# A change to a kernel

A Trainium2 kernel in Tile. Each change is traced through the code before it is run; then its result is given, and at the end why.

## The inputs

From the reference program:

~~~python
D_MODEL = 1024
BATCH = 1
SEQ = 1024
DEPTH = 2
N_MIXERS = 2
CONV_WIDTH = 3
HEAD_DIM = 64
N_Q_HEADS = D_MODEL // HEAD_DIM
N_KV_HEADS = 4
GROUP = N_Q_HEADS // N_KV_HEADS
WINDOW = 128
BLOCK = 128
D_FF = ((8 * D_MODEL // 3 + 255) // 256) * 256
QKV_WIDTH = (N_Q_HEADS + 2 * N_KV_HEADS) * HEAD_DIM
N_CONV_LAYERS = (DEPTH + 1) // 2
N_ATTN_LAYERS = DEPTH // 2
EPS = 1e-6
kernel_name = "hybrid_shortconv_swa_sink_alibi_swiglu"
_drawn_inputs = setup_inputs
def setup_inputs(seed: int = 0) -> dict:
    key = jax.random.key(seed)
    ks = jax.random.split(key, 14)
    f32 = jnp.float32
    d = D_MODEL
    def w(k, shape, fan_in):
        return jax.random.normal(k, shape, f32) * (fan_in ** -0.5)
    return {
        "x": jax.random.normal(ks[0], (BATCH, SEQ, d), f32),
        "conv_w_in": w(ks[1], (N_CONV_LAYERS, d, 3 * d), d),
        "conv_w": w(ks[2], (N_CONV_LAYERS, CONV_WIDTH, d), CONV_WIDTH),
        "conv_w_out": w(ks[3], (N_CONV_LAYERS, d, d), d),
        "attn_w_qkv": w(ks[4], (N_ATTN_LAYERS, d, QKV_WIDTH), d),
        "attn_q_gain": 1.0 + 0.05 * jax.random.normal(ks[5], (N_ATTN_LAYERS, HEAD_DIM), f32),
        "attn_k_gain": 1.0 + 0.05 * jax.random.normal(ks[6], (N_ATTN_LAYERS, HEAD_DIM), f32),
        "attn_sinks": 0.5 * jax.random.normal(ks[7], (N_ATTN_LAYERS, N_Q_HEADS), f32),
        "attn_w_o": w(ks[8], (N_ATTN_LAYERS, N_Q_HEADS * HEAD_DIM, d), N_Q_HEADS * HEAD_DIM),
        "norm_mixer": 1.0 + 0.05 * jax.random.normal(ks[9], (DEPTH, d), f32),
        "norm_ffn": 1.0 + 0.05 * jax.random.normal(ks[10], (DEPTH, d), f32),
        "ffn_w_gate_up": w(ks[11], (DEPTH, d, 2 * D_FF), d),
        "ffn_w_down": w(ks[12], (DEPTH, D_FF, d), D_FF),
    }
def setup_inputs(seed=0):
    import zlib
    import numpy as np
    out = dict(_drawn_inputs(seed))
    spreads = {}
    factors = {'attn_q_gain': 6.288, 'attn_k_gain': 6.275, 'attn_sinks': 200.0}
    for name, (base, spread) in spreads.items():
        noise = np.random.default_rng([zlib.crc32(name.encode()), seed]).standard_normal(out[name].shape)
        drawn = base * np.exp(spread * noise) if base else spread * noise
        out[name] = __import__('jax').numpy.asarray(drawn.astype(out[name].dtype))
    for name, factor in factors.items():
        out[name] = (out[name] * factor).astype(out[name].dtype)
    return out
~~~

## The kernel

This version passes the check below. Parts that the changes do not touch are left out, as marked.

~~~python
import heapq
from collections import deque
from contextlib import ExitStack
from types import SimpleNamespace
import concourse.bass as bass
import concourse.tile as tile
from concourse import mybir
from concourse._compat import with_exitstack
F32 = mybir.dt.float32
F32R = mybir.dt.float32r
AF = mybir.ActivationFunctionType
ALU = mybir.AluOpType
P = 128
D = 1024
T = 1024
NK = D // P
NB = T // P
HD = 64
NH = 16
DFF = 2816
NF = DFF // P
NCONV = 3
EPS = 1e-6
MASKED = -1e30
NKV = 4
# ... lines 26 to 28 left out
C_GAIN = 0
C_CONV = C_GAIN + 4 * NK
C_SINK = C_CONV + NCONV * NK
C_QG = C_SINK + NK
C_KG = C_QG + 1
C_INVS = C_KG + 1
C_NEGS = C_INVS + NH
C_ONES = C_NEGS + NK
# ... lines 37 to 39 left out
SUB = P // 2
KEYS = 3 * SUB
C_END = C_DIST + KEYS
LAG = 12
# ... lines 44 to 47 left out
REST = 2
# ... lines 49 to 51 left out
GROUP = 4
HALF = T // 2
RING = 8
PAIRS = NF // 2
# ... lines 56 to 59 left out
def trunk_kernel(ctx: ExitStack, tc: tile.TileContext, xT, small, w_in, w_out, w_qk, w_q, w_v, w_o, w_gu, w_dn, out):
# ... lines 61 to 65 left out
    def slot(tag, shape=(P, D), dtype=F32, bufs=1):
        uid[0] += 1
        return sb.tile(list(shape), dtype, tag=tag, name=f"{tag}_{uid[0]}", bufs=bufs)
    def pair_slot(tag):
        return slot(tag, (P, 2, D), F32R)
    def bank(tag):
        uid[0] += 1
        return pm.tile([P, 512], F32, tag=tag, name=f"{tag}_{uid[0]}", bufs=4 if tag == "acc" else 1)
    def plain(ap):
        return ap.bitcast(F32)
# ... lines 76 to 86 left out
        def load(self, src, k0, n):
            c = slice(k0 * P, (k0 + n) * P)
            nc.sync.dma_start(self.raw[:, c].rearrange("p (k c) -> p k c", c=P), src)
# ... lines 90 to 105 left out
    def load_w(src, n, hi_eng=act, lo_eng=dve):
        w = Weights()
        w.load(src, 0, n)
        w.split(0, n, hi_eng, lo_eng)
        return w
    SPARE = ("P0", "P1")
    class Acc:
        def __init__(self, tags=("acc", "acc")):
            self.parts = [(bank(tags[h]), slice(h * 512, h * 512 + 512)) for h in (0, 1)]
        def half(self, h):
            return self.parts[h][0]
    def product_step(ps, w, xs, k, first, last):
        wh = w.hi[:, k * P : (k + 1) * P]
        wl = w.lo[:, k * P : (k + 1) * P]
# ... lines 120 to 128 left out
    def product(ps, w, operands, n=None):
        n = n or len(operands)
        for k in range(n):
            yield from product_step(ps, w, operands[k], k, k == 0, k == n - 1)
    def run(gen):
        for _ in gen:
            pass
    def times(out_t, ps, in1):
        for src, c in ps.parts:
            dve.tensor_tensor(out_t[:, c], src, in1[:, c], ALU.mult)
    cst = slot("cst", (P, C_END))
# ... lines 140 to 143 left out
        slot(tag, bufs=2)
# ... lines 145 to 148 left out
    X = [slot(f"X{k}") for k in range(NK)]
    ident = cst[:, C_ID : C_ID + P]
    ones = cst[:, C_ONES : C_ONES + 1]
    half = cst[:, C_HALF : C_HALF + 2]
    dist = cst[:, C_DIST : C_DIST + KEYS]
    state = {}
    def finish_x(stage, m, first, hi_eng=act, ss_eng=pool, parts=1):
# ... lines 156 to 158 left out
        xs = pair_slot(f"XS{m}")
# ... lines 160 to 174 left out
            ss_eng.tensor_tensor(state["ss"], state["ss"], sq, ALU.add)
# ... lines 176 to 178 left out
        act.activation(y, t, AF.Exp, scale=-0.5)
# ... lines 180 to 192 left out
    def token_mean(h, m):
        ps = bank("P3")
        ss = state["ss", h]
# ... lines 196 to 198 left out
    def token_r_rows():
        ss = state["ss"]
        one = slot("s0", (P, P), F32R)
        dve.memset(plain(one), 1.0)
        hi, lo = slot("G3", dtype=F32R), slot("G4", dtype=F32R)
        m, t, rb = slot("G2"), slot("G5"), slot("G0")
        for h in range(2):
# ... lines 206 to 213 left out
            act.activation(rb[:, c], t[:, c], AF.Exp, scale=-0.5)
            dve.tensor_tensor(t[:, c], rb[:, c], rb[:, c], ALU.mult)
            dve.scalar_tensor_tensor(t[:, c], t[:, c], -0.5, m[:, c], ALU.mult, ALU.mult)
            dve.scalar_tensor_tensor(rb[:, c], t[:, c], 1.5, rb[:, c], ALU.add, ALU.mult)
        return rb
    def add_x(m, ps):
        for src, c in ps.parts:
            dve.tensor_tensor(X[m][:, c], src, X[m][:, c], ALU.add)
    def residual_tile(src, operands, m):
        w = load_w(src, len(operands))
        ps = Acc()
        yield from product(ps, w, operands)
        add_x(m, ps)
# ... lines 227 to 233 stand in the diff
        wc1 = Weights(("G9", "G10", "G8"))
        def load_b(k, n):
            wb.load_pairs(w_in[0], k, n)
# ... lines 237 to 240 left out
        def load_x(k, c=slice(0, D)):
            nc.sync.dma_start(X[k][:, c], xT[k * P : (k + 1) * P, c])
        act.preload_act_table_set("natural_log_exp_and_others")
        zero = slot("s1", (P, 512), F32R)
        dve.memset(plain(zero), 0.0)
        ps = bank("P3")
        for _ in range(WARM):
# ... lines 248 to 270 left out
        xs = [state["xs"][k] for k in range(NK)]
# ... lines 272 to 275 left out
        line = Line()
        at = line.at
        line.end = -2 * 18 * MM
# ... lines 279 to 281 left out
        rows = [None, None]
# ... lines 283 to 336 left out
            def copy(i):
                if not it:
                    it["x"] = slot(tag)
                act.copy(it["x"][:, halves[i]], ps.half(i))
# ... lines 341 to 343 left out
        def scale(h, m):
            c = halves[h]
            g = cst[:, C_GAIN + m : C_GAIN + m + 1]
            dve.scalar_tensor_tensor(X[m][:, c], X[m][:, c], g, rows[h], ALU.mult, ALU.mult)
# ... lines 348 to 350 left out
        def part(p, odd, h):
            return lambda: X[2 * p + odd][:, halves[h]]
# ... lines 353 to 386 left out
        for _ in range(3 * NK):
            line.work(2, next, c1)
        keep("c1", ps_c1, "G9", line.end + 0.05)
        Y = {}
# ... lines 391 to 394 left out
            def first():
                if h == 0:
                    Y[j] = slot(f"X{j}")
                act.activation(Y[j][:, c], u_of()[:, c], AF.Copy, scale=w[2])
# ... lines 399 to 439 left out
                def f():
                    units[u, "sa"] = slot(sa_tags[u])
                    act.copy(sa(0), get())
# ... lines 443 to 453 left out
                def f():
                    units[u, "s3"] = slot(f"s{u % 2}", (P, HALF))
                    act.copy(s3(), get())
# ... lines 457 to 539 left out
            def load():
                R[name] = slot(tag)
                nc.sync.dma_start(R[name], kept[name])
# ... lines 543 to 572 left out
        C_OF = {0: (0, 0), 1: (0, 0), 2: (0, 1), 3: (1, 1), 4: (1, 0), 5: (1, 1), 6: (0, 1)}
# ... lines 574 to 587 left out
        def lead_in(done):
# ... lines 589 to 636 left out
            first = {}
# ... lines 638 to 645 left out
            for k in range(1, KINDS):
# ... lines 647 to 656 left out
                if k == 4:
                    begin1 = line.end
            return begin1, line.end, s + 34.7
        channel_mixer(
# ... lines 661 to 664 left out
            raw_tags=("XS0",),
            extra_tags=("XS6", "XS7"),
            keep_tags=None,
# ... lines 668 to 673 stand in the diff
                ("XS4", "XS5"),
                ("A0", "A1"),
                ("XS6", "XS7"),
                ("A2", "A3"),
                ("A4", "A5"),
# ... lines 679 to 681 left out
    q_ops = tc.dram_tile((4, 4, P, D), F32, name="q_ops")
    xres = [tc.dram_tile((P, T), F32, name=f"xres{m}") for m in range(NK)]
    first_sums = [tc.dram_tile((4, GROUP, P, 5 * P), F32, name=f"s1_{l}") for l in range(2)]
    down_sums = [[tc.dram_tile((4, P, (PAIRS + 1) * P), F32, name=f"s2_{l}_{u}") for u in range(GROUP)] for l in range(2)]
    hidden = [[tc.dram_tile((KINDS, 2, P, HALF), F32, name=f"h_{l}_{i}") for i in range(SLOTS)] for l in range(2)]
    lo_half, hi_half = slice(0, HALF), slice(HALF, T)
    class Line:
# ... lines 689 to 693 left out
        def at(self, t, f, *args):
            self.n += 1
            heapq.heappush(self.heap, (t, self.n, f, args))
        def work(self, n, f, *args):
            self.parts.append((self.end, f, args))
            self.end += n * MM
        def until(self, t):
            while self.heap and self.heap[0][0] <= t + 1e-6:
                _, _, f, args = heapq.heappop(self.heap)
                f(*args)
        def run(self):
            for t, f, args in self.parts:
                self.until(t)
                f(*args)
            self.until(1e9)
# ... lines 709 to 733 left out
        for i, (to, of) in enumerate(((0, 2), (2, 3), (3, 0), (1, 3))):
# ... lines 735 to 745 left out
    def sums_in_place(it, i=0, n=2):
        raw = it["raw"]
# ... lines 748 to 757 left out
    def split_steps(out_hi, out_lo, raw, lo_eng=dve):
# ... lines 759 to 762 left out
    def split_steps_of_minus(out_hi, out_lo, raw, lo_eng=dve):
# ... lines 764 to 767 left out
    def scheme(line, ring_tags, before=None):
        at = line.at
# ... lines 770 to 787 left out
        raws = before.raws if before else {"n": 0}
# ... lines 789 to 793 left out
        def split_granule(it, raw_of, n, room, t, lo_eng=dve):
# ... lines 795 to 798 left out
                it["steps"] = split_steps(w[:, 0, 0 : n * P], w[:, 1, 0 : n * P], raw, lo_eng)
# ... lines 800 to 814 left out
        def ring_granule(n, ops_of, j, bank_of, start, stop, src=None, raw_of=None, room=None, split=True, lo_eng=dve, lead=LEAD):
# ... lines 816 to 832 left out
        return SimpleNamespace(
# ... lines 834 to 836 left out
            raws=raws,
# ... lines 838 to 844 left out
    def operands_of(line, slots):
        B = {k: [] for k in range(KINDS)}
        def put(k, p, src, t, lo_eng=dve, minus=False):
            it = {}
            split = split_steps_of_minus if minus else split_steps
            def hi():
                if not B[k]:
                    B[k] = [slot(tag, (P, 2, 2, HALF), F32R) for tag in slots[k]]
                o = B[k][p // 2][:, p % 2]
                it["steps"] = split(o[:, 0, :], o[:, 1, :], src(), lo_eng)
                it["steps"][0]()
# ... lines 856 to 862 stand in the diff
            at(t, f)
        n_op = len(operands)
        tail = n_op * 3 * MM
        unit = 12 * MM
        tools = scheme(line, [f"G{(3 + i) % RING}" for i in range(RING)], before)
# ... lines 868 to 871 left out
        def tail_weights(h, m, t):
            it = {}
            c = slice(0, n_op * P)
            if keep_tags is None:
                def load():
                    it["w"] = Weights()
                    it["w"].load(src_of(m), 0, n_op)
                def hi():
                    it["w"].alloc()
                    it["steps"] = split_steps(it["w"].hi[:, c], it["w"].lo[:, c], it["w"].raw[:, c])
                    it["steps"][0]()
# ... lines 883 to 888 left out
            elif h == 0:
                def load():
                    raw = slot("WR", (P, n_op * P), bufs=2)
                    nc.sync.dma_start(raw.rearrange("p (k c) -> p k c", c=P), src_of(m))
                    it["raw"] = raw
# ... lines 894 to 916 left out
        def tail_item(h, m, k0=0):
# ... lines 918 to 944 left out
            at(t + 1.6, lambda: dve.tensor_tensor(state[name], state[name], units["sq", h, m], ALU.add))
# ... lines 946 to 950 left out
            def mean():
                v["ps"] = bank("P3")
                ss = state["ss", h]
                for b in range(4):
                    pe.matmul(v["ps"][:, b : b + 1], ss[:, b * P : (b + 1) * P], ones, start=True, stop=True)
            def guess():
                v["m"] = slot("hr_m", (P, NB, 2), bufs=2)[:, 0:4, 0]
                v["r"] = slot("hr_t", (P, NB, 2), bufs=2)[:, 0:4, 0]
                dve.tensor_scalar(v["m"], v["ps"][:, 0:4], 1.0 / D, EPS, ALU.mult, ALU.add)
                rsqrt(v["r"], v["m"], (P, 4))
            def turn():
                units["rows", h] = bank("P2")
                for b in range(4):
                    row = v["r"][:, b : b + 1].to_broadcast([P, P])
                    pe.transpose(units["rows", h][:, b * P : (b + 1) * P], row, ident)
# ... lines 966 to 969 left out
        def scale(h, m):
            c = slice(h * HALF, h * HALF + HALF)
            g0 = C_GAIN + (1 if layer == 0 else 3) * NK
            g = cst[:, g0 + m : g0 + m + 1]
            dve.scalar_tensor_tensor(X[m][:, c], X[m][:, c], g, units["rows", h], ALU.mult, ALU.mult)
# ... lines 975 to 1016 left out
        for odd in (0, 1):
# ... lines 1018 to 1108 left out
                def f():
                    units[u, "sa"] = slot(f"G{8 + u % 4}", (P, 2, HALF))
                    act.copy(sa(0), get())
# ... lines 1112 to 1124 left out
                def f():
                    units[u, "s3"] = X[2 * u - 4][:, lo_half] if u in (2, 3) else slot(f"s{u}", (P, HALF))
                    act.copy(units[u, "s3"], get())
# ... lines 1128 to 1133 left out
                def f():
                    H[u] = slot(("X4", "X6", "X1", "X3")[u % 4])
                    product_hi()
# ... lines 1137 to 1139 left out
                def f():
                    tag = f"s{u % 2}" if u not in (2, 3) else "X0" if u == 2 else "X2"
                    units[u, "s3"] = slot(tag, (P, HALF))
                    act.copy(units[u, "s3"], get())
# ... lines 1144 to 1149 left out
                def f():
                    if not other:
                        H[u] = slot(("X4", "X6", "X1", "X3")[u % 4])
                    dve.scalar_tensor_tensor(H[u][:, lo_half], get(), -1.0, sa(0), ALU.mult, ALU.mult)
# ... lines 1154 to 1166 left out
                    def f():
                        tt["a"], tt["b"] = slot("X5", (P, 2, HALF)), slot("X7", (P, 2, HALF))
                        he = H[u - 1]
                        dve.tensor_tensor(tt["b"][:, 1], he[:, hi_half], he[:, lo_half], ALU.subtract)
                        dve.tensor_tensor(tt["a"][:, 0], tt["b"][:, 1], H[u][:, hi_half], ALU.subtract)
# ... lines 1172 to 1211 left out
        xs = {}
        def next_operand(m, h, t):
            c = slice(h * HALF, h * HALF + HALF)
            def hi():
                g = cst[:, C_GAIN + next_stage * NK + m : C_GAIN + next_stage * NK + m + 1]
                if m not in xs:
                    xs[m] = pair_slot(f"XS{m}")
                act.activation(xs[m][:, 0, c], X[m][:, c], AF.Copy, scale=g)
            def lo():
                g = cst[:, C_GAIN + next_stage * NK + m : C_GAIN + next_stage * NK + m + 1]
                dve.scalar_tensor_tensor(xs[m][:, 1, c], X[m][:, c], g, plain(xs[m][:, 0, c]), ALU.mult, ALU.subtract)
            at(t, hi)
            at(t + 0.9, lo)
        def down_product(u, k, granules):
            m1, m2 = 2 * u, 2 * u + 1
# ... lines 1227 to 1237 left out
            t = line.end
            m, h = {0: (m1, 0), 1: (m1, 0), 2: (m1, 1), 3: (m2, 1), 4: (m2, 0), 5: (m2, 1), 6: (m1, 1)}[k]
            c = slice(h * HALF, h * HALF + HALF)
# ... lines 1241 to 1243 left out
                return
            if next_stage is None:
                at(t + 0.8, lambda: nc.sync.dma_start(out[m * P : (m + 1) * P, c], X[m][:, c]))
# ... lines 1247 to 1253 stand in the diff
                else:
                    units["sq", k, u] = sq
            at(t + 0.8, square)
            if not first:
                at(t + 1.6, lambda: dve.tensor_tensor(state["ss", h], state["ss", h], units["sq", k, u], ALU.add))
            if k == 6:
                next_operand(m, h, t + 0.85)
        steady = lambda u, k: unit_product(u, k, {1: "P1", 5: "P0", 6: "P0"}.get(k, "acc"), True)
        steady_begins = line.end
        steady(GROUP, 0)
        steady(GROUP, 1)
        begin = line.end + 7 * (NF - GROUP) * unit - 2 * unit
# ... lines 1266 to 1281 left out
        for m in range(GROUP):
            dst = [down_sums[layer][m][i][:, 0 : PAIRS * P] for i in range(4)]
            parts = [w_dn[layer, 2 * m + r][:, c] for r in (0, 1) for c in (0, 1)]
# ... lines 1285 to 1297 left out
        def load_hidden(k, i, t, t_split):
            n = min(2, PAIRS - 2 * i)
            it = {}
            def load():
                it["tag"] = staging.popleft()
                it["raw"] = slot(it["tag"], (P, 2, HALF))[:, 0:n]
                nc.sync.dma_start(it["raw"], hidden[layer][i][k, 0:n].rearrange("j p c -> p j c"))
            def hi():
                o = HB[k][i] = slot(slots2[k][i], (P, 2, 2, HALF), F32R)
                split = split_steps_of_minus if k in (4, 6) else split_steps
                it["steps"] = split(o[:, 0:n, 0, :], o[:, 0:n, 1, :], it["raw"])
                it["steps"][0]()
            def lo():
                it["steps"][1]()
                staging.append(it["tag"])
# ... lines 1313 to 1324 left out
        for m, d in ((0, 1.0), (2, 1.5), (1, 2.0), (3, 2.5), (4, 17.0), (6, 20.0), (5, 22.0), (7, 22.5)):
            at(begin + d, load_x, m)
# ... lines 1327 to 1329 left out
        assert abs(line.end - begin - GROUP * down) < 1e-3
        for k in range(1, KINDS):
            if k == KINDS - 1 and next_stage is not None:
                t = line.end
                for i, (m, h) in enumerate([(m, 0) for m in range(NK)] + [(m, 1) for m in range(1, NK, 2)]):
# ... lines 1335 to 1357 stand in the diff
                pe.matmul(st[:, o : o + 2], sq[:, b * P : (b + 1) * P], half, start=True, stop=True)
        def head_mean(st):
            m = slot("hr_m", (P, NB, 2), bufs=2)
            dve.scalar_tensor_tensor(
# ... lines 1362 to 1368 stand in the diff
            return m
        def head_log(m):
            y = slot("hr_y", (P, NB, 2), bufs=3)
            act.activation(y, m, AF.Ln)
            return y
        def head_guess(y, inv):
            act.activation(y, y, AF.Exp, scale=-0.5)
            t = slot("hr_t", (P, NB, 2), bufs=2)
            dve.tensor_tensor(t, y, y, ALU.mult)
            if inv is not None:
                dve.tensor_tensor(y, y, inv.unsqueeze(1).to_broadcast([P, NB, 2]), ALU.mult)
            return t
# ... lines 1381 to 1413 stand in the diff
                if i % 2 == 0:
                    pb = bank("acc")
# ... lines 1416 to 1445 stand in the diff
        def turn_blocks(pb, wide):
            for b in range(4):
                t = slice(b * P, (b + 1) * P)
                pe.transpose(pb[:, t], wide[:, t], ident)
        def scale_rows(raw, wide, q, pb):
# ... lines 1451 to 1477 stand in the diff
        least = {}
        S = {}
        PT = {}
        PV = {}
        def keep_q(i, acc, raw=None, side=None, later=0):
            t = {"raw": raw, "both": side}
            def copy(h):
                if t["raw"] is None:
                    t["raw"] = slot("G7")
                src, c = acc.parts[h]
                act.copy(t["raw"][:, c], src)
# ... lines 1489 to 1499 left out
            def mean():
                t["m"] = head_mean(t["st"])
                t["y"] = head_log(t["m"])
            def guess():
                t["t"] = head_guess(t["y"], cst[:, C_INVS + 2 * i : C_INVS + 2 * i + 2])
# ... lines 1505 to 1655 left out
            def scale():
                c = slice(k * 2 * P, (k + 1) * 2 * P)
                o = O[p, h][:, :, c].rearrange("p e (s q) -> p s e q", q=SUB)
                dve.tensor_tensor(o, o, it["ps"].rearrange("p (s e q) -> p s e q", s=4, q=SUB), ALU.mult)
# ... lines 1660 to 1675 left out
        NU = len(units)
        pos = {"n": -LAG, "step": 0, "free": "P1", "piece": 0}
# ... lines 1678 to 1687 left out
        def step(work, full=True):
# ... lines 1689 to 1712 left out
        def split_o(i, tag, d):
            o_split[i] = pair_slot(tag)
            for h in (0, 1):
                hi, lo = split_o_half(i, h, pool)
                plan(d + h, hi)
                plan(d + h + 0.5, lo)
        def split_o_half(i, h, lo_eng):
            hi, lo = (o_split[i][:, j, h * HALF : h * HALF + HALF] for j in (0, 1))
            raw = lambda: O[i // 2, h][:, i % 2, :]
            return (
# ... lines 1723 to 1769 stand in the diff
            plan(-0.5 if pos["piece"] == 0 else 0, f)
# ... lines 1771 to 1777 stand in the diff
            even_raw = {}
            last_raw = {}
            banks = {}
            loads = [(k, p) for _, k in seq if k in STREAMED for p in range(NK // 2)]
            ring = [xs[2 * p][:, :, hi_half] for p in range(NK // 2)] + [spare]
            first_rooms = {}
            used = {"n": 0}
            def room(n):
                if n < 5:
                    return ring[n]
                if n < 8:
                    if n not in first_rooms:
                        first_rooms[n] = slot(("G10", "G11", "G9")[n - 5], (P, 2, HALF), F32R)
# ... lines 1791 to 1797 left out
            def after_use(n):
                if n < 5:
                    load_operand(n + 8)
                elif n >= 8:
                    load_operand(n + 5)
            def load_granule(j):
                if j < len(seq):
# ... lines 1805 to 1807 left out
                    nc.sync.dma_start(raws[:, j % 2], src)
                elif j == len(seq):
                    nc.sync.dma_start(raws[:, j % 2].rearrange("p (k c) -> p k c", c=P), w_o[0][:, 0 : len(early), :])
# ... lines 1811 to 1817 stand in the diff
                if not last_raw:
                    both = slot("XS7", (P, 2, D))
                    last_raw[0] = both[:, 0], both[:, 1]
                return last_raw[0]
            def finish(u, k):
                ps = banks[u, {0: "a", 1: "b", 2: "a", 3: "a", 4: "d", 5: "e", 6: "e"}[k]]
                if not even_raw:
                    even_raw[0] = slot("G7")
# ... lines 1826 to 1847 stand in the diff
                    return xs[2 * p][:, :, lo_half]
                if k in (1, 6):
                    return xs[2 * p + 1][:, :, halves_of[k == 6]]
                return room(used["n"])
            def work():
                n = 0
                for j, (u, k) in enumerate(seq):
# ... lines 1855 to 1858 left out
                    if (u, name) not in banks:
                        banks[u, name] = bank("acc")
                    ps, g = banks[u, name], grans[j % 2]
                    for p in range(NK // 2):
                        x = operand(k, p)
                        c = slice(p * P, (p + 1) * P)
                        begin, end = k in (0, 1, 4, 5) and p == 0, p == NK // 2 - 1
                        for i, (w, b) in enumerate(((0, 0), (0, 1), (1, 0))):
# ... lines 1867 to 1874 left out
                            if last and end:
                                finish(u, k)
                            if n % 7 in (2, 4, 5, 0):
                                yield
            w_last = SimpleNamespace(hi=grans[len(seq) % 2][:, 0], lo=grans[len(seq) % 2][:, 1])
            return SimpleNamespace(
                work=work, load_granule=load_granule, split_granule=split_granule, load_operand=load_operand, odd_raw=odd_raw, w_last=w_last
# ... lines 1882 to 1889 stand in the diff
            pairs.load_operand(4)
            for n in (5, 6):
                pairs.load_operand(n)
            acc = Acc()
            work = product(acc, w, xs)
            for k in range(NK):
                step(work)
# ... lines 1897 to 1900 left out
            run(work)
            pairs.load_operand(7)
            keep_q(1, acc, pairs.odd_raw)
            work = pairs.work()
# ... lines 1905 to 1913 left out
            first_w = {}
            for m in range(NK):
                acc = Acc()
                work = product(acc, w, o_split, len(early))
                for k in range(len(early)):
                    if m + 1 < NK and k == 0:
                        w_next = Weights()
                        w_next.load(w_o[m + 1][:, 0 : len(early), :], 0, len(early))
                    if todo and pos["n"] >= 2 * NB * (todo[0] // 2 + 1) + 8:
                        split_o(todo.pop(0), free.pop(0), 0)
                    if m == NK - 1 and k == 0:
                        for t, tag in ((NK - 2, "XS0"), (NK - 1, "XS2")):
                            o_split[t] = pair_slot(tag)
                            for i, f in enumerate(split_o_half(t, 0, dve)):
                                plan(0.5 + i, f)
                        for t, tag in enumerate(("WH", "WL")):
                            raw = slot("WR", (P, len(late) * P), bufs=2)
                            nc.sync.dma_start(raw.rearrange("p (k c) -> p k c", c=P), w_o[t][:, len(early) :, :])
# ... lines 1932 to 1938 stand in the diff
                plan(0, lambda m=m, acc=acc: add_x(m, acc))
                w = w_next
            assert pos["n"] == NU + 3 and not todo
            while agenda:
                planned_early()
                planned()
        begin_with = []
        for e in (0, 1):
            wide, rows, scale = divisions[NK // 2 - 1, 1, e]
            hi, lo = split_o_half(NK - 2 + e, 1, dve)
            begin_with += [(0.0 + 2.7 * e, wide), (2.6 + 2.5 * e, rows), (2.6 + 2.5 * e, scale), (6.5 + 1.2 * e, hi), (7.5 + 1.2 * e, lo)]
        channel_mixer(
# ... lines 1951 to 1954 left out
            begin_with=begin_with,
            first_w=first_w,
            raw_tags=("A1", "A0"),
            extra_tags=("A5", "A0"),
            keep_tags=("WH", "WL", "A2", "A3", "A4"),
            slots=(
# ... lines 1961 to 1963 left out
                ("XS0", "XS2"),
                ("A5", "A0"),
                ("A3", "A4"),
# ... lines 1967 to 1974 stand in the diff
    return np.ascontiguousarray(w.reshape(k, P, m, P).transpose(2, 1, 0, 3))
def _pair_tiles(w):
    import numpy as np
# ... lines 1978 to 2007 left out
    rows = np.arange(NH * HD).reshape(NH, HD)
# ... lines 2009 to 2011 left out
    wv = qkv[:, NH * HD + 256 :]
# ... lines 2013 to 2017 left out
        "w_qk": _tiles(qk),
# ... lines 2019 to 2025 left out
def kernel(**inputs):
# ... lines 2027 to 2031 left out
    args = [
        nc.dram_tensor(f"in_{n}", arrays[n].shape, mybir.dt.from_np(arrays[n].dtype), kind="ExternalInput").ap()
        for n in _NAMES
    ]
    args.append(nc.dram_tensor("out_0", (D, T), F32, kind="ExternalOutput").ap())
# ... lines 2037 to 2040 left out
~~~

## The check

Each version is built for the chip and then run in the instruction-level simulator with its race detector on. The run must end, and the outputs must be finite and agree with the reference within bounds. A version can fail by a data race, a semaphore race, a deadlock, NaN or inf, wrong values, a read of memory that it has not written, or a refusal by the build. The simulator fills memory that was never written with NaN and refuses most reads of bytes that still belong to an earlier tile. Tile gives a tile its slot at its first write; tiles of one tag take their slots in the order in which the code first writes them, while other ready work may be reordered; a deadlock over slots is found when the kernel is built.

## Change 1, to the kernel above

~~~diff
--- before.py
+++ after.py
@@ -227,7 +227,7 @@
     def issue_behind(op, other, reason):
         info = mybir.DependencyInfo(mybir.DependencyClass.NoSync, mybir.DependencyReason.DATA)
         tc.add_manual_dep(op.ins, other.ins.name, info, reason=reason)
-    def conv_layer():
+    def conv_layer(follow):
         xs = {}
         ps_b, ps_x, ps_c = Acc(), Acc(), Acc(SPARE)
         wb, wx, wc = Weights(), Weights(), Weights(("G8", "G6", "G7"))
@@ -668,6 +668,7 @@
             line=line,
             lead_in=lead_in,
             before=tools,
+            follow=follow,
             slots=(
                 ("XS0", "XS1"),
                 ("XS2", "XS3"),
@@ -856,7 +857,7 @@
             line.at(t, hi)
             line.at(t + 0.9, lambda: it["steps"][1]())
         return B, put
-    def channel_mixer(layer, next_stage, src_of, operands, raw_tags, extra_tags, keep_tags, slots, begin_with=(), first_w=None, line=None, lead_in=None, before=None):
+    def channel_mixer(layer, next_stage, src_of, operands, raw_tags, extra_tags, keep_tags, slots, begin_with=(), first_w=None, line=None, lead_in=None, before=None, follow=None):
         line = line or Line()
         at = line.at
         for t, f in begin_with:
@@ -1247,7 +1248,10 @@
                 return
             first = (k, u) in ((1, 0), (5, 0))
             def square():
-                sq = slot(f"s{h}", (P, HALF)) if first else slot("WL", (P, HALF), bufs=2)
+                if first or k == 6:
+                    sq = slot(f"s{h}" if first else f"G{8 + u % 2}", (P, HALF))
+                else:
+                    sq = slot("WL", (P, HALF), bufs=2)
                 act.activation(sq, X[m][:, c], AF.Square)
                 if first:
                     state["ss", h] = sq
@@ -1335,23 +1339,26 @@
                     next_operand(m, h, t + 0.5 + 2.0 * i)
             for u in range(GROUP):
                 down_product(u, k, [0, 1, 2])
+        if follow:
+            state["xs"] = xs
+            follow(line)
         E = mybir.EngineType
         with tc.manual_schedule(engines={E.PE, E.Activation, E.DVE, E.Pool, E.SP}):
             line.run()
-        if next_stage is not None:
-            state["xs"] = xs
     def after_silu(op):
         issue_behind(op, state["silu"], "of use to the attention layer only")
     def attention_layer():
-        xs = [state["xs"][k] for k in range(NK)]
+        line = yield
+        at = line.at
+        begin = line.end
+        xs = state["xs"]
         sinks = cst[:, C_SINK : C_SINK + NK]
-        sinks_op = dve.tensor_scalar(sinks, sinks, -1.0, None, ALU.mult)
         qkg = cst[:, C_QG : C_QG + 1]
-        qkg_op = dve.scalar_tensor_tensor(
-            qkg, qkg, 1.0 / HD**0.5, cst[:, C_KG : C_KG + 1], ALU.mult, ALU.mult
-        )
-        after_silu(sinks_op)
-        after_silu(qkg_op)
+        minus_gain = slot("minus_gain", (P, NK))
+        def constants():
+            dve.tensor_scalar(sinks, sinks, -1.0, None, ALU.mult)
+            dve.scalar_tensor_tensor(qkg, qkg, 1.0 / HD**0.5, cst[:, C_KG : C_KG + 1], ALU.mult, ALU.mult)
+            dve.tensor_scalar(minus_gain, cst[:, C_GAIN + 2 * NK : C_GAIN + 3 * NK], -1.0, None, ALU.mult)
         def head_stats(st, sq, b0, n):
             for b in range(n):
                 o = 2 * (b0 + b)
@@ -1362,7 +1369,7 @@
                 m,
                 st[:, 0 : 2 * NB].rearrange("p (b h) -> p b h", h=2),
                 1.0 / HD,
-                eps_r.unsqueeze(2).to_broadcast([P, NB, 2]),
+                it["eps"].unsqueeze(2).to_broadcast([P, NB, 2]),
                 ALU.mult,
                 ALU.add,
             )
@@ -1381,33 +1388,42 @@
         def head_newton(y, t, m):
             dve.scalar_tensor_tensor(t, t, -0.5, m, ALU.mult, ALU.mult)
             dve.scalar_tensor_tensor(y, t, 1.5, y, ALU.add, ALU.mult)
-        def head_r(m):
-            y = head_log(m)
-            head_newton(y, head_guess(y, None), m)
-            return y
+        it = {}
         v = []
-        minus_gain = slot("minus_gain", (P, NK))
-        dve.tensor_scalar(minus_gain, cst[:, C_GAIN + 2 * NK : C_GAIN + 3 * NK], -1.0, None, ALU.mult)
-        def operand_sums(p, tags):
-            tiles = [slot(tag, (P, 2, 2, HALF), F32R) for tag in tags]
-            t1, t2, t3, t4 = (a[:, i] for a in tiles for i in (0, 1))
-            raw = lambda t: plain(t[:, 1])
+        def operand_sums(p, tags, t):
+            s = {}
             even, odd = 2 * p, 2 * p + 1
             ge, go = (cst[:, C_GAIN + 2 * NK + m : C_GAIN + 2 * NK + m + 1] for m in (even, odd))
             mo = minus_gain[:, odd : odd + 1]
-            b12 = plain(t4[:, 0])
-            act.activation(b12, X[even][:, hi_half], AF.Copy, scale=ge)
-            dve.scalar_tensor_tensor(raw(t1), X[even][:, lo_half], ge, b12, ALU.mult, ALU.subtract)
-            dve.scalar_tensor_tensor(raw(t2), X[odd][:, hi_half], mo, raw(t1), ALU.mult, ALU.subtract)
-            dve.scalar_tensor_tensor(raw(t3), X[odd][:, hi_half], go, b12, ALU.mult, ALU.subtract)
-            dve.scalar_tensor_tensor(raw(t4), X[odd][:, lo_half], mo, raw(t2), ALU.mult, ALU.subtract)
-            for t in (t1, t2, t3, t4):
-                act.copy(t[:, 0], raw(t))
-                dve.tensor_tensor(t[:, 1], raw(t), plain(t[:, 0]), ALU.subtract)
-            for i, a in enumerate(tiles):
-                nc.gpsimd.dma_start(
-                    q_ops[p, 2 * i : 2 * i + 2].rearrange("k p c -> p k c"), plain(a).rearrange("p k j c -> p k (j c)")
-                )
+            def first():
+                s["tiles"] = [slot(tag, (P, 2, 2, HALF), F32R) for tag in tags]
+                s["t"] = [a[:, i] for a in s["tiles"] for i in (0, 1)]
+                s["raw"] = [plain(x[:, 1]) for x in s["t"]]
+                s["b12"] = plain(s["t"][3][:, 0])
+                act.activation(s["b12"], X[even][:, hi_half], AF.Copy, scale=ge)
+            def sum_(i):
+                raw = s["raw"]
+                of, g, less = (
+                    (X[even][:, lo_half], ge, s["b12"]),
+                    (X[odd][:, hi_half], mo, raw[0]),
+                    (X[odd][:, hi_half], go, s["b12"]),
+                    (X[odd][:, lo_half], mo, raw[1]),
+                )[i]
+                dve.scalar_tensor_tensor(raw[i], of, g, less, ALU.mult, ALU.subtract)
+            def hi(i):
+                act.copy(s["t"][i][:, 0], s["raw"][i])
+            def lo(i):
+                dve.tensor_tensor(s["t"][i][:, 1], s["raw"][i], plain(s["t"][i][:, 0]), ALU.subtract)
+            def store(i):
+                dst = q_ops[p, 2 * i : 2 * i + 2].rearrange("k p c -> p k c")
+                nc.gpsimd.dma_start(dst, plain(s["tiles"][i]).rearrange("p k j c -> p k (j c)"))
+            at(t, first)
+            for n, i in enumerate((0, 2, 1, 3)):
+                at(t + 0.7 + 0.7 * n, sum_, i)
+                at(t + 1.45 + 0.7 * n, hi, i)
+                at(t + 3.5 + 0.7 * n, lo, i)
+            for i in (0, 1):
+                at(t + 6.4, store, i)
         def project_v(q):
             ps = []
             for i in range(4):
@@ -1416,30 +1432,23 @@
                 ps.append(pb[:, (i % 2) * 256 : (i % 2) * 256 + 256])
                 t = slice((4 * q + i) * P, (4 * q + i + 1) * P)
                 for k in range(NK):
-                    wh, wl = wv[k // 4]
+                    wh, wl = it["wv"][k // 4]
                     c = slice((k % 4) * 256, (k % 4) * 256 + 256)
                     pe.matmul(ps[i], xs[k][:, 0, t], wh[:, c], start=k == 0, stop=False)
                     pe.matmul(ps[i], xs[k][:, 0, t], wl[:, c], start=False, stop=False)
                     pe.matmul(ps[i], xs[k][:, 1, t], wh[:, c], start=False, stop=k == NK - 1)
             return ps
-        def keep_v(q, ps):
-            for i in range(4):
-                rb = r[:, 4 * q + i : 4 * q + i + 1]
+        def keep_v(q, i):
+            if True:
+                if i == 0:
+                    v.append(slot(f"A{4 + q}", (P, 4, NKV, 2, HD), F32R))
+                ps = it["v", q]
+                rb = it["r"][:, 4 * q + i : 4 * q + i + 1]
                 hi, lo = v[q][:, i, :, 0, :], v[q][:, i, :, 1, :]
                 src = ps[i].rearrange("p (g d) -> p g d", d=HD)
                 act.activation(hi, src, AF.Copy, scale=rb)
                 dve.scalar_tensor_tensor(lo, src, rb, plain(hi), ALU.mult, ALU.subtract)
         kz = {}
-        def project_k(g):
-            ps = Acc()
-            w_k[g].split(0, NK, act, dve)
-            run(product(ps, w_k[g], xs))
-            raw = slot(f"G{3 + g}")
-            sq = slot(f"G{g}")
-            for src, c in ps.parts:
-                act.activation(raw[:, c], src, AF.Copy, scale=qkg)
-                act.activation(sq[:, c], src, AF.Square)
-            return raw, sq
         def spread(eng, wide, y):
             copy = act.copy if eng is act else eng.tensor_copy
             copy(wide.rearrange("p (b h d) -> p b h d", b=4, h=2), y.unsqueeze(3).to_broadcast([P, 4, 2, HD]))
@@ -1451,27 +1460,148 @@
             turn_blocks(pb, wide)
             c = slice(q * 512, q * 512 + 512)
             dve.tensor_tensor(raw[:, c], raw[:, c], pb, ALU.mult)
-        def keep_k(g, raw, y):
-            wide = slot(f"G{5 + g}")
-            for q in range(2):
-                w = wide[:, q * 512 : q * 512 + 512]
-                spread(act, w, y[:, 4 * q : 4 * q + 4, :])
-                scale_rows(raw, w, q, bank(("P0", "P1")[q]))
-            hi, lo = pair_slot(f"A{2 * g}"), pair_slot(f"A{2 * g + 1}")
-            for e in range(2):
-                rows = slice(e * HD, (e + 1) * HD)
-                rest = slice((1 - e) * HD, (2 - e) * HD)
-                act.copy(hi[rows, e, :], raw[rows, :])
-                dve.tensor_copy(hi[rest, e, :], raw[rows, :])
-                dve.tensor_tensor(lo[rows, e, :], raw[rows, :], plain(hi[rows, e, :]), ALU.subtract)
-                dve.tensor_tensor(lo[rest, e, :], raw[rows, :], plain(hi[rows, e, :]), ALU.subtract)
-            kz[g] = (hi, lo)
-        g2 = slot("G2")
-        s_bufs = [slot("s0", (P, 2, 2 * P))]
-        s_bufs += [g2[:, h * 512 : h * 512 + 512].rearrange("p (e c) -> p e c", e=2) for h in (0, 1)]
-        for s in s_bufs:
-            after_silu(pool.memset(s[:, 0, KEYS:], 0.0))
-            after_silu(pool.memset(s[:, 1, 0:SUB], 0.0))
+        s_bufs = []
+        def score_buffers():
+            g2 = slot("G2")
+            s_bufs.append(slot("s0", (P, 2, 2 * P)))
+            s_bufs.extend(g2[:, h * 512 : h * 512 + 512].rearrange("p (e c) -> p e c", e=2) for h in (0, 1))
+            for s in s_bufs:
+                pool.memset(s[:, 0, KEYS:], 0.0)
+                pool.memset(s[:, 1, 0:SUB], 0.0)
+        def keys_and_values():
+            def load(name, src, n, t):
+                def f():
+                    it[name] = Weights()
+                    nc.sync.dma_start(it[name].raw.rearrange("p (k c) -> p k c", k=n), src)
+                at(t, f)
+            def split(name, t, t_lo, hi_eng, lo_eng):
+                def hi():
+                    w = it[name]
+                    w.alloc()
+                    act.copy(w.hi, w.raw) if hi_eng is act else hi_eng.tensor_copy(w.hi, w.raw)
+                def lo():
+                    w = it[name]
+                    lo_eng.tensor_tensor(w.lo, w.raw, plain(w.hi), ALU.subtract)
+                at(t, hi)
+                at(t_lo, lo)
+            def split_v(q):
+                raw = it["wv", q].raw
+                hi, lo = (slot(f"G{8 + 2 * i + q}", dtype=F32R) for i in (0, 1))
+                dve.tensor_copy(hi, raw)
+                dve.tensor_tensor(lo, raw, plain(hi), ALU.subtract)
+                it.setdefault("wv", []).append((hi, lo))
+            t = begin
+            at(t - 150.0, act.preload_act_table_set, "natural_log_exp_and_others")
+            at(t - 20.0, constants)
+            load(("k", 0), w_qk[NK], NK, t - 12.0)
+            load(("k", 1), w_qk[NK + 1], NK, t - 9.0)
+            split(("k", 0), t - 5.5, t - 4.4, act, dve)
+            split(("k", 1), t + 2.2, t + 3.4, act, dve)
+            for q in (0, 1):
+                load(("wv", q), w_v[:, 4 * q : 4 * q + 4, :], 4, t + (-2.5, 4.7)[q])
+                at(t + (7.0, 13.5)[q], split_v, q)
+                load(("q", q), w_qk[q], NK, t + 15.5 + q)
+                split(("q", q), t + (28.0, 44.0)[q], t + (29.0, 45.0)[q], dve, pool)
+            operand_sums(0, ("A2", "A3"), t - 1.0)
+            operand_sums(1, ("A0", "A1"), t + 5.5)
+            operand_sums(2, ("A4", "A5"), t + 13.0)
+            operand_sums(3, ("A2", "A3"), t + 19.5)
+            at(t + 16.0, score_buffers)
+            def project(name):
+                it[name, "acc"] = Acc()
+                yield from product(it[name, "acc"], it[name], xs)
+            def project_work(name):
+                steps = project(name)
+                for _ in range(3 * NK):
+                    line.work(2, next, steps)
+            def keep_sums(g, i):
+                src, c = it[("k", g), "acc"].parts[i]
+                if i == 0:
+                    it["raw", g] = slot(f"G{3 + g}")
+                    it["sq", g] = slot(f"G{g}")
+                act.activation(it["raw", g][:, c], src, AF.Copy, scale=qkg)
+                act.activation(it["sq", g][:, c], src, AF.Square)
+            def project_keys(g):
+                project_work(("k", g))
+                for i in (0, 1):
+                    at(line.end + 0.05 + 0.01 * i, keep_sums, g, i)
+            def mean():
+                ps = bank("P3")
+                for b in range(NB):
+                    c = slice(b % 4 * P, (b % 4 + 1) * P)
+                    pe.matmul(ps[:, b : b + 1], state["ss", b // 4][:, c], ones, start=True, stop=True)
+                it["ps"] = ps
+            def token_rows():
+                m = slot("rs_m", (P, NB))
+                it["r"], it["eps"] = slot("r", (P, NB)), slot("eps_r", (P, NB))
+                dve.tensor_scalar(m, it["ps"][:, 0:NB], 1.0 / D, EPS, ALU.mult, ALU.add)
+                dve.tensor_scalar(it["eps"], m, EPS, None, ALU.mult)
+                rsqrt(it["r"], m, (P, NB))
+            def key_stats(g):
+                def stats():
+                    it["st", g] = bank("acc")
+                    head_stats(it["st", g], it["sq", g], 0, NB)
+                def log():
+                    it["m", g] = head_mean(it["st", g])
+                    it["y", g] = head_log(it["m", g])
+                def guess():
+                    it["t", g] = head_guess(it["y", g], None)
+                line.work(4, stats)
+                t = line.end
+                at(t + 0.1, log)
+                at(t + 0.9, guess)
+                at(t + 1.6, lambda: head_newton(it["y", g], it["t", g], it["m", g]))
+                def wide(q):
+                    if q == 0:
+                        it["wide", g] = slot(f"G{5 + g}")
+                    spread(act, it["wide", g][:, q * 512 : q * 512 + 512], it["y", g][:, 4 * q : 4 * q + 4, :])
+                for q in (0, 1):
+                    at(t + 2.5 + 0.6 * q, wide, q)
+            def key_rows(g):
+                def turn():
+                    for q in (0, 1):
+                        it["rows", q] = bank(("P0", "P1")[q])
+                        turn_blocks(it["rows", q], it["wide", g][:, q * 512 : q * 512 + 512])
+                def scale(q):
+                    raw = it["raw", g][:, q * 512 : q * 512 + 512]
+                    dve.tensor_tensor(raw, raw, it["rows", q], ALU.mult)
+                line.work(4, turn)
+                t = line.end
+                for q in (0, 1):
+                    at(t + 0.05 + 0.7 * q, scale, q)
+                def part(e, i):
+                    if g not in kz:
+                        kz[g] = pair_slot(f"A{2 * g}"), pair_slot(f"A{2 * g + 1}")
+                    hi, lo = kz[g]
+                    raw = it["raw", g]
+                    rows, rest = (slice(x * HD, (x + 1) * HD) for x in (e, 1 - e))
+                    if i == 0:
+                        act.copy(hi[rows, e, :], raw[rows, :])
+                    elif i == 1:
+                        dve.tensor_copy(hi[rest, e, :], raw[rows, :])
+                    else:
+                        to = rows if i == 2 else rest
+                        dve.tensor_tensor(lo[to, e, :], raw[rows, :], plain(hi[rows, e, :]), ALU.subtract)
+                for e in (0, 1):
+                    for i, d in enumerate((1.5, 1.5, 2.8, 4.0)):
+                        at(t + d + 3.2 * e, part, e, i)
+            def project_values(q):
+                def f():
+                    it["v", q] = project_v(q)
+                line.work(51, f)
+                for i in range(4):
+                    at(line.end + 0.05 + 0.45 * i, keep_v, q, i)
+            project_keys(0)
+            line.work(4, mean)
+            at(line.end + 0.05, token_rows)
+            project_keys(1)
+            key_stats(0)
+            project_values(0)
+            key_rows(0)
+            key_stats(1)
+            project_values(1)
+            key_rows(1)
+            project_work(("q", 0))
         Q = {}
         O = {}
         sums = {}
@@ -1723,47 +1853,8 @@
                 lambda: act.copy(hi, raw()),
                 lambda: lo_eng.tensor_tensor(lo, raw(), plain(hi), ALU.subtract),
             )
-        after_silu(act.preload_act_table_set("natural_log_exp_and_others"))
-        w_k = []
-        for g in range(2):
-            w_k.append(Weights())
-            w_k[g].load(w_qk[NK + g], 0, NK)
-        k0 = project_k(0)
-        operand_sums(0, ("A2", "A3"))
-        wv = []
-        for q in range(2):
-            raw = slot("WR", bufs=2)
-            nc.sync.dma_start(raw.rearrange("p (k c) -> p k c", c=256), w_v[:, 4 * q : 4 * q + 4, :])
-            hi = slot(f"G{8 + q}", dtype=F32R)
-            lo = slot(f"G{10 + q}", dtype=F32R)
-            dve.tensor_copy(hi, raw)
-            dve.tensor_tensor(lo, raw, plain(hi), ALU.subtract)
-            wv.append((hi, lo))
-        operand_sums(1, ("A0", "A1"))
-        r = token_r()
-        eps_r = slot("eps_r", (P, NB))
-        dve.tensor_scalar(eps_r, state["mean"], EPS, None, ALU.mult)
-        k1 = project_k(1)
-        st = bank("acc")
-        head_stats(st, k0[1], 0, NB)
-        m0 = head_mean(st)
-        y0 = head_r(m0)
-        operand_sums(2, ("A4", "A5"))
-        v += [slot(f"A{4 + q}", (P, 4, NKV, 2, HD), F32R) for q in range(2)]
-        v_ps = project_v(0)
-        keep_v(0, v_ps)
-        keep_k(0, k0[0], y0)
-        operand_sums(3, ("A2", "A3"))
-        st = bank("acc")
-        head_stats(st, k1[1], 0, NB)
-        m1 = head_mean(st)
-        y1 = head_r(m1)
-        v_ps = project_v(1)
-        keep_v(1, v_ps)
-        keep_k(1, k1[0], y1)
-        w = load_w(w_qk[0], NK, dve, pool)
-        acc = Acc()
-        run(product(acc, w, xs))
+        keys_and_values()
+        yield
         early = list(range(EARLY))
         late = list(range(EARLY, NK))
         def soon(f):
@@ -1771,7 +1862,7 @@
         def query_pairs():
             seq = [(u, k) for u in range(1, NK // 2) for k in QUERY_ORDER]
             raws = slot("WR", (P, 2, 4 * P), bufs=2)
-            held = slot("WR", (P, 2, 4 * P), bufs=2)[:, 0]
+            held = slot("WR", (P, 2, HALF), bufs=2)
             spare = slot("WH", (P, 2, HALF), F32R, bufs=2)
             odd_raw = slot("WH", bufs=2)
             grans = [slot("WL", (P, 2, 4 * P), F32R, bufs=2) for _ in range(2)]
@@ -1811,7 +1902,8 @@
             def split_granule(j, i):
                 g, c = grans[j % 2], slice(i * 2 * P, (i + 1) * 2 * P)
                 act.copy(g[:, 0, c], raws[:, j % 2, c])
-                pool.tensor_tensor(g[:, 1, c], raws[:, j % 2, c], plain(g[:, 0, c]), ALU.subtract)
+                lo_eng = dve if j < 3 else pool
+                lo_eng.tensor_tensor(g[:, 1, c], raws[:, j % 2, c], plain(g[:, 0, c]), ALU.subtract)
             def raw_of_odd(u):
                 if u + 1 < NK // 2:
                     return odd_raw, None
@@ -1826,22 +1918,22 @@
                 even = even_raw[0]
                 odd = lambda h: raw_of_odd(u)[0][:, halves_of[h]]
                 if k == 0:
-                    soon(lambda: act.copy(even[:, lo_half], ps))
+                    soon(lambda: act.copy(held[:, 1], ps))
                 if k == 5:
-                    soon(lambda: act.activation(held, ps, AF.Copy, scale=-1.0))
+                    soon(lambda: act.activation(held[:, 0], ps, AF.Copy, scale=-1.0))
                 if k == 2:
                     soon(lambda: act.copy(even[:, hi_half], ps))
                 if k == 6:
                     soon(lambda: dve.tensor_tensor(even[:, hi_half], ps, even[:, hi_half], ALU.add))
                 if k == 1:
-                    soon(lambda: dve.tensor_tensor(even[:, lo_half], ps, even[:, lo_half], ALU.add))
+                    soon(lambda: dve.tensor_tensor(even[:, lo_half], ps, held[:, 1], ALU.add))
                     keep_q(2 * u, None, even)
                 if k == 3:
-                    soon(lambda: dve.tensor_tensor(odd(1), held, ps, ALU.subtract))
+                    soon(lambda: dve.tensor_tensor(odd(1), held[:, 0], ps, ALU.subtract))
                     soon(lambda: act.activation(odd(0), ps, AF.Copy, scale=-1.0))
                 if k == 4:
                     soon(lambda: dve.tensor_tensor(odd(0), odd(0), ps, ALU.subtract))
-                    keep_q(2 * u + 1, None, *raw_of_odd(u), later=3)
+                    keep_q(2 * u + 1, None, *raw_of_odd(u), later=3 if u + 1 < NK // 2 else 2)
             halves_of = (lo_half, hi_half)
             def operand(k, p):
                 if k == 0:
@@ -1882,8 +1974,8 @@
             )
         E = mybir.EngineType
         with tc.manual_schedule(engines={E.PE, E.Activation, E.DVE, E.Pool, E.SP}):
-            keep_q(0, acc)
-            w = load_w(w_qk[1], NK, dve, pool)
+            keep_q(0, it[("q", 0), "acc"])
+            w = it["q", 1]
             pairs = query_pairs()
             for j in (0, 1):
                 pairs.load_granule(j)
@@ -1932,7 +2024,7 @@
                             first_w[t] = {"w": slot(tag, (P, 2, len(late) * P), F32R, bufs=2)}
                             for i, f in enumerate(split_steps(first_w[t]["w"][:, 0], first_w[t]["w"][:, 1], raw)):
                                 plan(1 + t + 0.5 * i, f)
-                    step(work, full=k != REST and pos["n"] < NU + 3)
+                    step(work, full=(k != REST or m in (2, 5)) and pos["n"] < NU + 3)
                     if m + 1 < NK and k in (1, 2):
                         w_next.split(2 * (k - 1), 2, act, pool)
                 run(work)
@@ -1967,8 +2059,11 @@
                 ("A1", "A2"),
             ),
         )
-    conv_layer()
-    attention_layer()
+    attention = attention_layer()
+    next(attention)
+    conv_layer(attention.send)
+    for _ in attention:
+        pass
 def _tiles(w):
     import numpy as np
     k, m = w.shape[0] // P, w.shape[1] // P
~~~

### Trace

1. Hunks in order.
 - `conv_layer(follow)` and `channel_mixer(... follow=None)` pass a callable through.
 - `square` takes `G8`/`G9` instead of `WL` for `k == 6`.
 - `state["xs"] = xs; follow(line)` runs before `line.run()`.
 - `attention_layer` becomes a generator. The constants, `operand_sums`, `keep_v`, key work, statistics, `s_bufs` and weight loads become timed callbacks.
 - The separate block that issued them is removed.
 - `held` grows to `(P, 2, HALF)` and `held[:, 1]` carries the kind 0 sum. `split_granule` uses `dve` for `j < 3`, `later` is 2 for the last pair, and `full` is also set for m 2 and 5.
 - The tail drives the generator.

2. Does the generator protocol reach every part? `next(attention)` stops at `line = yield`. `conv_layer(attention.send)` calls `follow(line)`, which resumes with the line and runs to the bare `yield` after `keys_and_values()`. The final `for` runs the remainder. All `at` and `work` calls precede `line.run()`, so even `t - 150.0` is in the heap. The second mixer has `follow=None` and never reads `state["xs"]` in printed code.

3. Is `xs` complete when used? It is now a dict, filled by `hi` in `next_operand`. `product` evaluates `len(operands)` at its first `next`, at `begin`. The twelve early entries hold h=0 for m 0..7 at offsets 0.5 to 14.5 from the start of kind 6, and the project's first step follows all four kind 6 products. By the printed count of 11 pairs and 3 matmuls per product, that is about 28 us if MM is near the 0.216 us the Trainium skill gives in "TensorE: Matmul & The Clock Gate" for N=512. So n is 8. The last halves, m=6 h=1, come at 0.85 and 1.75 after `begin`; step k=6 starts 36 MM later, about 7.8. The writes precede the reads in code.

4. Project step count: 8 k, 3 terms, 2 halves give 48 matmuls, and 24 `next` calls of 2 match it. `keep_sums` at `line.end + 0.05` comes after the last step. `qkg` was written at `t - 20.0`.

5. `WR`, two slots, in order: k0 at -12, k1 at -9, wv0 at -2.5 (k0 split ended -4.4), wv1 at 4.7 (k1 split 3.4), q0 at 15.5 (wv0 split 7.0), q1 at 16.5 (wv1 split 13.5), then `raws` and `held`. Each reuse follows its old readers. `WH`/`WL`: k0 at -5.5, k1 at 2.2, q0 at 28 (k0 product ends near 10.4), q1 at 44 (k1 ends near 21.6). Then `spare`, `odd_raw` and `grans` follow. No waiting cycle appears. `w = it["q", 1]` was split at 44 and 45, within the line.

6. `operand_sums` order: sum 0 at 0.7, sum 2 at 1.4, sum 1 at 2.1, sum 3 at 2.8. Could `b12` or a raw be destroyed early? `b12` is `t[3][:, 0]`, overwritten by hi(3) at 3.55; its readers are sums 0 and 2. `raw[0]` is read by sum 1 at 2.1 and overwritten by lo(0) at 3.5. `raw[1]` is read at 2.8, overwritten at 4.9. The last lo is at 5.6 and the stores are at 6.4. The formulas equal the removed ones. The dependency on each DMA is Tile's.

7. The A tags: sums 0 on A2/A3 at -1, 1 on A0/A1 at 5.5, 2 on A4/A5 at 13, 3 on A2/A3 at 19.5. A4 for `v[0]` comes at 155 MM, about 33.5, after the store at 19.4. `kz[0]` takes A0/A1 after the store at 11.9, and `kz[1]` takes A2/A3 after 25.9. Which tags kind 6 hidden operands hold is in a left-out line (`slots2`). If A2/A3 are among them, the ACT write at -1 waits for matmuls that printed code does not make wait for it.

8. X readiness: sums 0 read X0 and X1. X0 h=1 is final after u=0 of kind 6. X6 and X7 are read at 19.5. `next_operand` only reads X.

9. `s0` is `state["ss", 0]` and is also retaken by `score_buffers`. `mean` reads it at 48 MM, about 10.4, against 16.0 for the memsets. The kind 6 square additions end at 1.6 after `begin`. `state["ss", h]` is not replaced for `k == 6`, since `first` holds only for (1,0) and (5,0). The G8/G9 squares precede `split_v` at 7.0 and 13.5. The slot of 2 KiB fits under the 4 KiB tag.

10. PSUM, four `acc` banks: k0 takes 2, k1 takes 2, stats 0 the fifth. k0's readers were emitted long before. Values 0 takes 2: `keep_sums(1, i)` at +0.05 precedes it at +0.86. Stats 1 and values 1 take those freed by `log` and by `keep_v(0, i)` (up to +1.4 against +1.73). `v` pairs share a bank with sequential groups: the second `start` clears bits, not the finished data, as the Trainium skill says in "PSUM — Partial Sum Buffer". `mean` writes eight single-shot columns, with the same reasoning.

11. Key chain: log 0.1, guess 0.9, newton 1.6, wide 2.5 and 3.1, turn after a 51 MM block. `scale` ends at 0.75, parts start at 1.5. In `part`, subtraction at 2.8 and 4.0 reads `hi[rows]` written at 1.5. Both inputs start on the same partition, so the two-quadrant hang of the VectorE page does not arise. GpSimd touches only SBUF (`s_bufs`, q lo).

12. Does `it["eps"]` keep its meaning? `m` is mean plus EPS, `eps = m * EPS` is issued before `rsqrt`, and equals EPS divided by r squared. It is written before `log` uses it. The later `it["ps"]` in a printed `scale` belongs to an attention helper whose dict is in left-out lines.

13. `held`: kind 0 fills half 1, kind 1 reads it; kind 5 fills half 0, kind 3 reads it. The halves are disjoint and both are F32, 4 KiB in all, the `WR` size. `later=2` still lies behind the `soon` writes, given that kind 1 uses 0. More `full` steps are capped by `pos["n"] < NU + 3`, so the assertion is not overshot; how many steps feed it is partly left out.

14. The table preload at -150 lies inside the down phase, where the printed activations are Copy and Square. The ScalarE page says cheap functions such as copy sit in every set.

15. Weighing: no printed line gives a fault. The riskiest new access is the `s0` reuse and the A2/A3 write at -1; the first is closed by `line.work(4, mean)` ahead of `at(t + 16.0, score_buffers)`, while the second rests on slot release. The remaining risk is in left-out slot lists and step counts. The forecast is a pass.

Verdict before the run: it passes the check (chance of passing: 77 in 100).

### Result

The version passed the check. It also gave the right result on a Trainium2 chip.

## Why change 1 passed

A near version read memory that it had not written, or went out of bounds:

~~~text
RuntimeError: Attempt to read data for sbuf tensor XS6_1117_7598 (id: 947) accessed memory that's potentially conflicting with
  - XS6_1051_7218 (line 68, id: 885)
~~~

From that version to this one:

~~~diff
--- before.py
+++ after.py
@@ -1510,5 +1510,9 @@
             def project(name):
                 it[name, "acc"] = Acc()
-                run(product(it[name, "acc"], it[name], xs))
+                yield from product(it[name, "acc"], it[name], xs)
+            def project_work(name):
+                steps = project(name)
+                for _ in range(3 * NK):
+                    line.work(2, next, steps)
             def keep_sums(g, i):
                 src, c = it[("k", g), "acc"].parts[i]
@@ -1519,5 +1523,5 @@
                 act.activation(it["sq", g][:, c], src, AF.Square)
             def project_keys(g):
-                line.work(6 * NK, project, ("k", g))
+                project_work(("k", g))
                 for i in (0, 1):
                     at(line.end + 0.05 + 0.01 * i, keep_sums, g, i)
@@ -1598,5 +1602,5 @@
             project_values(1)
             key_rows(1)
-            line.work(6 * NK, project, ("q", 0))
+            project_work(("q", 0))
         Q = {}
         O = {}
~~~

The weak place is the start of the first key projection. The change queues it on the mixer's own `line`, right behind the last kind 6 product, where `begin = line.end`. At that time `XS6` is only half filled. For u=3, k=6, `next_operand(m, h, t + 0.85)` writes the second half of `xs[6]`: `hi` at 0.85 and `lo` at 1.75 after `begin`.

What keeps it right is `yield from product(...)` driven by `line.work(2, next, steps)`. Each `next` is a separate part of the line, and `until(t)` issues due callbacks before it. Operand 6 is first read after 36 matmuls, about 7.8 us after `begin`, so both writes come earlier in code order.

The near version had `run(product(...))` in one callback. All 48 matmuls were issued at `begin`, before the callbacks at 0.85 and 1.75, so the read of `XS6` came before its second half was written. The message fits: a read of `XS6_1117_7598` met bytes still held by the older `XS6_1051_7218`. It names no reading instruction, but the two versions differ only in how the three projections are issued, and those for `("k", 1)` and `("q", 0)` start long after 1.75, so the reader is the product for `("k", 0)`. The deciding rule, from the task text and the message, is that bytes of a slot still belong to the earlier tile until the new one writes them.

The trace in hindsight. Step 3 decided it: it set 0.85 and 1.75 against 7.8 for k=6, the race the near version lost. Step 15 ranks the `s0` reuse and the A2/A3 write at -1 as riskiest, though the near run failed at `XS6`.

Step 1 is false in "`held` grows to `(P, 2, HALF)`": the tile was already `(P, 2, 4 * P)`, the same 512 columns; only the view widened.

Step 10 is false in "Stats 1 and values 1 take those freed by `log` and by `keep_v(0, i)` (up to +1.4 against +1.73)": stats 1 runs at +0.86, before the last `keep_v`, and a bank freed by `keep_sums` is still idle.

Steps 4, 7, 12 and 13 leaned on left-out lines: the yield points, `slots2`, an attention dict and the steps feeding the assertion. The pass settles these doubts for the checked build.

To carry over. When a product is moved onto a timed line behind the code that writes its operands, compare the issue time of the first read of each operand with the time of its last write callback, and check whether the product is issued in steps or in one callback.
